# A change to a kernel

A Trainium2 kernel in Tile for eight cores. Each change is traced through the code before it is run; then its result is given, and at the end why.

## The inputs

From the reference program:

~~~python
D_MODEL = 1024
BATCH = 1
SEQ = 512
DEPTH = 1
MIX_WIDTH = D_MODEL
ATTN_WIDTH = D_MODEL // 2
HGRN_WIDTH = MIX_WIDTH - ATTN_WIDTH
DIFF_HEADS = 4
DIFF_VDIM = ATTN_WIDTH // DIFF_HEADS
DIFF_QK = DIFF_VDIM // 2
Q_BLOCK = 128
HGRN_HEADS = 4
HGRN_DIM = HGRN_WIDTH // HGRN_HEADS
HGRN_CHUNK = 64
PEER_HEADS = 8
N_KEYS = 128
N_EXPERTS = N_KEYS * N_KEYS
PEER_TOPK = 16
PEER_QDIM = 256
PEER_QHALF = PEER_QDIM // 2
PEER_TOKEN_BLOCK = 128
N_MOD = 6
EPS = 1e-6
SPLIT_SIZES = [DIFF_HEADS * 2 * DIFF_QK, DIFF_HEADS * 2 * DIFF_QK, ATTN_WIDTH,
               HGRN_WIDTH, HGRN_WIDTH, HGRN_WIDTH, HGRN_WIDTH]
IN_COLS = sum(SPLIT_SIZES)
SPLIT_POINTS = [int(v) for v in np.cumsum(SPLIT_SIZES)[:-1]]
kernel_name = "hybrid_diffattn_hgrn2_peer_block"
_drawn_inputs = setup_float32
def setup_float32(seed: int = 0) -> dict:
    key = jax.random.key(0)
    ks = jax.random.split(key, 20)
    f32 = jnp.float32
    D = D_MODEL
    nrm = lambda k, shp, s: jax.random.normal(k, shp, f32) * s
    gain = lambda k, shp: 1.0 + 0.02 * jax.random.normal(k, shp, f32)
    return {
        "x": nrm(ks[0], (BATCH, SEQ, D), 1.0),
        "c": nrm(ks[1], (BATCH, D), 1.0),
        "w_ada": nrm(ks[2], (DEPTH, D, N_MOD * D), 0.5 * D ** -0.5),
        "b_ada": nrm(ks[3], (DEPTH, N_MOD * D), 0.02),
        "g_pre_mix": gain(ks[4], (DEPTH, D)),
        "g_post_mix": gain(ks[5], (DEPTH, D)),
        "g_pre_ffn": gain(ks[6], (DEPTH, D)),
        "g_post_ffn": gain(ks[7], (DEPTH, D)),
        "w_in": nrm(ks[8], (DEPTH, D, IN_COLS), D ** -0.5),
        "lam_qk": nrm(ks[9], (DEPTH, 4, DIFF_QK), 0.1),
        "g_diff_sub": gain(ks[10], (DEPTH, DIFF_VDIM)),
        "lb_theta": nrm(ks[11], (DEPTH + 1, HGRN_WIDTH), 0.1),
        "g_hgrn_out": gain(ks[12], (DEPTH, HGRN_DIM)),
        "w_out": nrm(ks[13], (DEPTH, MIX_WIDTH, D), MIX_WIDTH ** -0.5),
        "w_pq": nrm(ks[14], (DEPTH, D, PEER_HEADS * PEER_QDIM), D ** -0.5),
        "sub_keys": nrm(ks[15], (DEPTH, PEER_HEADS, 2, N_KEYS, PEER_QHALF), PEER_QHALF ** -0.5),
        "expert_u": nrm(ks[16], (DEPTH, N_EXPERTS, D), D ** -0.5),
        "expert_v": nrm(ks[17], (DEPTH, N_EXPERTS, D), D ** -0.5),
    }
def setup_float32(seed=0):
    import zlib
    import numpy as np
    out = dict(_drawn_inputs(seed))
    spreads = {}
    factors = {'g_post_ffn': 8.0, 'lam_qk': 3.484, 'lb_theta': 4.566, 'g_hgrn_out': 3.08}
    for name, (base, spread) in spreads.items():
        noise = np.random.default_rng([zlib.crc32(name.encode()), seed]).standard_normal(out[name].shape)
        drawn = base * np.exp(spread * noise) if base else spread * noise
        out[name] = __import__('jax').numpy.asarray(drawn.astype(out[name].dtype))
    for name, factor in factors.items():
        out[name] = (out[name] * factor).astype(out[name].dtype)
    return out
def setup_inputs():
    return {k: jnp.asarray(v).astype(jnp.bfloat16) for k, v in setup_float32(0).items()}
~~~

## The kernel

This version passes the check below. Parts that the changes do not touch are left out, as marked.

~~~python
import contextlib
import ml_dtypes
import numpy as np
import concourse.bass as bass
import concourse.tile as tile
from concourse import mybir
from concourse.kernels.custom_comms.mesh import tile_mesh_einops_device
F32 = mybir.dt.float32
BF = mybir.dt.bfloat16
U32 = mybir.dt.uint32
U8 = mybir.dt.uint8
F16 = mybir.dt.float16
F32R = mybir.dt.float32r
ET = mybir.EngineType
ACTF = mybir.ActivationFunctionType
ALU = mybir.AluOpType
AX = mybir.AxisListType
GRP = [list(range(8))]
ALL = ("core_a", "core_b", "hbm")
LNEXP = "natural_log_exp_and_others"
EPS = 1e-6
def input_shard_spec():
    return {
        "c": (None, ALL),
        "w_ada": (None, ALL, None),
        "lb_theta": (None, ("core_b", "hbm")),
        "expert_u": (None, ALL, None),
        "expert_v": (None, ALL, None),
    }
def _consts():
    p = np.arange(128)
    ident = np.eye(128, dtype=np.float32)
    iota = np.broadcast_to(np.arange(128, dtype=np.float32), (128, 128))
    causal = np.where(p[None, :] > p[:, None], np.float32(-1e30), np.float32(0))
    blk = (p[:, None] // 8 == p[None, :] // 8).astype(np.float32)
    s, t = (p % 32)[:, None], np.arange(32)[None, :]
    diag = (s == t).astype(np.float32)
    masks = [((s // (2 * m) == t // (2 * m)) & ((s // m) % 2 == 0) & ((t // m) % 2 == 1)).astype(np.float32) for m in (1, 2, 4, 8, 16)]
    return np.concatenate([ident, iota, causal, blk, diag] + masks, axis=1).astype(ml_dtypes.bfloat16)
def kernel(tc, ins, outs):
    nc = tc.nc
    V, S, G, T = nc.vector, nc.scalar, nc.gpsimd, nc.tensor
    PS = bass.MemoryType.PSUM
    out = outs[0]
    def mm(o, l, r, start, stop, **kw):
        T.matmul(o, lhsT=l, rhs=r, start=start, stop=stop, **kw)
    def tt(eng, o, a, b, op):
        eng.tensor_tensor(out=o, in0=a, in1=b, op=op)
    def ts(eng, o, i, s1, op0, s2=None, op1=None):
        kw = {} if op1 is None else {"op1": op1}
        eng.tensor_scalar(out=o, in0=i, scalar1=s1, scalar2=s2, op0=op0, **kw)
    def act(o, i, f, **kw):
        S.activation(out=o, in_=i, func=f, **kw)
    def cp(eng, o, i):
        if eng is S:
            S.activation(out=o, in_=i, func=ACTF.Copy)
        else:
            eng.tensor_copy(out=o, in_=i)
    MUL, ADD, SUB = ALU.mult, ALU.add, ALU.subtract
    pid_sp = nc.sync.partition_id()
    pid = nc.partition_id()
    pid4 = pid // 4
    with contextlib.ExitStack() as es:
        cst = es.enter_context(tc.tile_pool(name="cst", bufs=1))
        psp = es.enter_context(tc.tile_pool(name="psp", bufs=1, space=PS))
        banks = [psp.tile([128, 512], F32, name=f"bk{i}") for i in range(8)]
        def bk(i):
            return banks[i][:]
        def bkb(i):
            return banks[i][:].bitcast(BF)
        es.enter_context(tc.manual_schedule(engines={ET.PE, ET.Activation, ET.DVE, ET.SP}))
        ctab = nc.inline_tensor(_consts(), name="ctab")
        cbf = cst.tile([128, 704], BF, name="cbf")
        identb = cbf[:, 0:128]
        iotab = cbf[:, 128:256]
        causb = cbf[:, 256:384]
        identf = cst.tile([128, 128], F32, name="identf")
        blkones = cst.tile([128, 128], F32, name="blkones")
        lmask = cst.tile([128, 5, 32], U8, name="lmask")
        onesr = cst.tile([128, 128], F32R, name="onesr")
        onesf = cst.tile([128, 128], F32, name="onesf")
        epsb = cst.tile([128, 1], F32, name="epsb")
        mhalf = cst.tile([128, 4], F32, name="mhalf")
        vecs = cst.tile([128, 84], F32, name="vecs")
        mod = cst.tile([128, 48], F32, name="mod")
        A1 = cst.tile([128, 8], F32, name="A1")
        G1 = cst.tile([128, 8], F32, name="G1")
        A2 = cst.tile([128, 8], F32, name="A2")
        G2 = cst.tile([128, 8], F32, name="G2")
        lam = cst.tile([128, 1], F32, name="lam")
        lbc = cst.tile([128, 5], F32, name="lbc")
        UT = cst.tile([128, 8, 2048], BF, name="UT")
        keyT = cst.tile([128, 16, 128], BF, name="keyT")
        xoT = cst.tile([128, 8, 64], F32, name="xoT")
        x1T = cst.tile([128, 8, 64], F32, name="x1T")
        qhl = cst.tile([128, 16, 2, 64], BF, name="qhl")
        h2hl = cst.tile([128, 2, 8, 64], BF, name="h2hl")
        h2all = cst.tile([128, 8, 8, 64], BF, name="h2all")
        x1t = cst.tile([128, 4, 128], F32, name="x1t")
        G2t = cst.tile([128, 128], F32, name="G2t")
        wout = cst.tile([128, 8, 1024], BF, name="wout")
        wpq = cst.tile([128, 8, 2048], BF, name="wpq")
        tm = cst.tile([128, 5, 128], F32, name="tm")
# ... lines 104 to 106 left out
        V.tensor_copy(out=onesr[:], in_=onesf[:])
        with contextlib.ExitStack() as ea:
            pa = ea.enter_context(tc.tile_pool(name="pa", bufs=1))
            wz = pa.tile([128, 128], BF, name="wz")
            G.memset(wz[:], 0.0)
            cc = pa.tile([128, 1], BF, name="cc")
            wada = pa.tile([128, 6144], BF, name="wada")
            xt = pa.tile([128, 4, 1024], BF, name="xt")
            rows = pa.tile([84, 128], BF, name="rows")
            lqb = pa.tile([128, 4, 64], BF, name="lqb")
            win = pa.tile([128, 8, 4, 128], BF, name="win")
            xo = pa.tile([64, 1024], BF, name="xo")
            keys = pa.tile([128, 16, 128], BF, name="keys")
            mp_a = pa.tile([128, 16], F32, name="mp_a")
            mp_b = pa.tile([128, 32], F32, name="mp_b")
            cs = pa.tile([128, 8, 64], F16, name="cs")
            cr = pa.tile([128, 8, 64], F16, name="cr")
            dma, dma2 = nc.sync.dma_start, nc.scalar.dma_start
            dma(out=cc[:], in_=ins["c"][:, :].rearrange("o p -> p o"))
            dma2(out=cbf[:, 0:256], in_=ctab[:, 0:256])
            S.preload_act_table_set("exp_and_others")
            for i in range(2):
                dma(out=wada[:, 1024 * i:1024 * i + 1024], in_=ins["w_ada"][0, :, 1024 * i:1024 * i + 1024])
            for i in range(4):
                (dma2 if i % 2 else dma)(out=xt[:, i, :], in_=ins["x"][0, i * 128:(i + 1) * 128, :])
            col0 = (pid_sp % 4) * 128 + (pid_sp // 4) * 1536
            def load_win(j):
                dma(out=win[:, :, j, :], in_=ins["w_in"][0, :, bass.ds(col0 + j * 512, 128)].rearrange("(k p) c -> p k c", p=128))
# ... lines 135 to 142 left out
            cf = pa.tile([128, 4], F32, name="cf")
            chl = pa.tile([128, 2], BF, name="chl")
# ... lines 145 to 150 left out
            V.tensor_copy(out=identf[:], in_=identb)
            def modcols(ps, lo, js):
                for j in js:
                    mm(ps[:, j, :], wada[:, (lo + j) * 128:(lo + j + 1) * 128], chl[:], True, True)
            def modsum(mr, lo, n):
                V.tensor_reduce(out=mod[:, lo:lo + n], in_=mr[:].rearrange("p r f -> p f r"), axis=AX.X, op=ADD)
                tt(V, mod[:, lo:lo + n], mod[:, lo:lo + n], vecs[:, lo:lo + n], ADD)
            def warm(n):
                for _ in range(n):
                    mm(bk(7)[:, 384:512], wz[:], wz[:], True, True)
# ... lines 161 to 165 left out
            mr_a = pa.tile([128, 8, 16], F32, name="mr_a")
            tile_mesh_einops_device(tc, mr_a[:], mp_a[:], repeat="R P F -> S P R F", replica_groups=GRP)
            uq = [pa.tile([128, 2, 1024], BF, name="uq", bufs=4) for _ in range(8)]
            def load_u(i):
                dma(out=uq[i][:], in_=ins["expert_u"][0, 256 * i:256 * i + 256, :].rearrange("(b p) d -> p b d", p=128))
            V.tensor_copy(out=win[0:1, 0, 1, 0:1], in_=mp_a[0:1, 0:1])
# ... lines 172 to 177 left out
            for i in range(2):
                dma(out=wout[:, 4 * i:4 * i + 4, :], in_=ins["w_out"][0, 512 * i:512 * i + 512, :].rearrange("(k p) d -> p k d", p=128))
            def load_pq(i):
                dma(out=wpq[:, :, 512 * i:512 * i + 512], in_=ins["w_pq"][0, :, 512 * i:512 * i + 512].rearrange("(k p) d -> p k d", p=128))
            dma(out=keys[:], in_=ins["sub_keys"][0, :, :, :, :].rearrange("h j n d -> n (h j) d"))
            dma(out=xo[:], in_=ins["x"][0, bass.ds(pid_sp * 64, 64), :])
            load_pq(0)
            ssq = pa.tile([128, 4], F32, name="ssq")
            rst = pa.tile([128, 4], F32, name="rst")
            sqj = pa.tile([128, 1024], BF, name="sqj")
            dgh = pa.tile([128, 4, 128], BF, name="dgh")
            dgl = pa.tile([128, 4, 128], BF, name="dgl")
            sqv = pa.tile([128, 1024], BF, name="sqv")
            for i in range(4):
                if i % 2:
                    V.scalar_tensor_tensor(out=sqv[:], in0=xt[:, i, :], scalar=1.0, in1=xt[:, i, :], op0=MUL, op1=MUL, accum_out=ssq[:, i:i + 1])
                else:
                    act(sqj[:], xt[:, i, :], ACTF.Square, accum_out=ssq[:, i:i + 1])
            act(rst[:], ssq[:], ACTF.Ln, scale=1.0 / 1024, bias=epsb[:])
            act(rst[:], rst[:], ACTF.Exp, scale=-0.5)
            for i in range(4):
                ts(V, dgh[:, i, :], identf[:], rst[:, i:i + 1], MUL)
            for i in range(4):
                V.scalar_tensor_tensor(out=dgl[:, i, :], in0=identf[:], scalar=rst[:, i:i + 1], in1=dgh[:, i, :], op0=MUL, op1=SUB)
            vps = bkb(5)[:, 0:84]
            T.transpose(vps, rows[:], identb[:84, :84])
            V.tensor_copy(out=vecs[:], in_=vps)
            XB = (0, 1, 2, 3, 6, 7, 0, 1)
            def xtr(k, i):
                o = bk(XB[k])[:, i * 128:(i + 1) * 128]
                mm(o, xt[:, i, k * 128:(k + 1) * 128], dgh[:, i, :], True, False)
                mm(o, xt[:, i, k * 128:(k + 1) * 128], dgl[:, i, :], False, True)
# ... lines 210 to 214 left out
            hh = pa.tile([128, 8, 512], F16, name="hh")
# ... lines 216 to 225 left out
            for k in range(8):
                mm(bk(7), win[:, k, 3, :], hh[:, k, :], k == 0, k == 7)
            for i in range(4):
                for k in range(8):
                    mm(bk(6)[:, i * 128:(i + 1) * 128], hh[:, k, i * 128:(i + 1) * 128], win[:, k, 2, :], k == 0, k == 7)
            lqp = pa.tile([128, 2, 64], F32, name="lqp")
            lqs = pa.tile([128, 2], F32, name="lqs")
# ... lines 233 to 250 left out
            gate = pa.tile([128, 512], F32, name="gate")
            vv = pa.tile([128, 4, 128], F32, name="vv")
            def utr(e, bank, eng):
                up = bkb(bank).rearrange("p (a b) -> p a b", b=128)
                for k in range(8):
                    T.transpose(up[:, k, :], uq[e // 2][:, e % 2, k * 128:(k + 1) * 128], identb)
                cp(eng, UT[:, :, e * 128:(e + 1) * 128], up)
            xf32 = xt[:].rearrange("p a b -> p (a b)").bitcast(F32)
            hf32 = hh[:].rearrange("p a b -> p (a b)").bitcast(F32)
            with tc.If(pid4 < 1) as cmp:
                with contextlib.ExitStack() as e3:
                    sa = e3.enter_context(tc.tile_pool(name="sa", bufs=2))
                    sb1 = e3.enter_context(tc.tile_pool(name="sb1", bufs=1))
                    kT = sb1.tile([128, 512], F32, name="kT")
                    qT = sb1.tile([128, 512], F32, name="qT")
                    V.tensor_copy(out=kT[:], in_=bk(5))
                    cp(S, qT[:], bk(4))
                    aT = sb1.tile([128, 4, 512], F32, name="aT")
                    eo = sb1.tile([128, 1024], F32, name="eo")
                    def scores(q):
                        nk = (q + 1) * 128
                        for j in range(2):
                            s = bk(2 * (q % 2) + j)
                            l = qT[64 * j:64 * j + 64, q * 128:nk]
                            if q:
                                mm(s[:, :nk - 128], l, kT[64 * j:64 * j + 64, :nk - 128], True, True)
                            mm(s[:, nk - 128:nk], l, kT[64 * j:64 * j + 64, nk - 128:nk], True, False)
                            mm(s[:, nk - 128:nk], identb, causb, False, True)
                    def soft_a(q):
                        nk = (q + 1) * 128
                        st = sa.tile([128, 8], F32, name="st")
                        e = (eo[:] if q % 2 else xf32[:, 0:1024]).rearrange("p (a b) -> p a b", a=2)
                        for j in range(2):
                            s = bk(2 * (q % 2) + j)
                            V.tensor_reduce(out=st[:, j:j + 1], in_=s[:, :nk], axis=AX.X, op=ALU.max)
                            ts(V, st[:, 2 + j:3 + j], st[:, j:j + 1], -0.125, MUL)
                            act(e[:, j, :nk], s[:, :nk], ACTF.Exp, scale=0.125, bias=st[:, 2 + j:3 + j], accum_out=st[:, 4 + j:5 + j])
                        return st, e
                    def soft_b(q, st, e):
                        nk = (q + 1) * 128
                        V.reciprocal(out=st[:, 6:8], in_=st[:, 4:6])
                        tt(V, st[:, 7:8], st[:, 7:8], lam[:], MUL)
                        ts(V, e[:, 0, :nk], e[:, 0, :nk], st[:, 6:7], MUL)
                        V.scalar_tensor_tensor(out=e[:, 1, :nk], in0=e[:, 1, :nk], scalar=st[:, 7:8], in1=e[:, 0, :nk], op0=MUL, op1=ADD)
                    def atrans(q, e):
                        tp = bk(4 + q % 2).rearrange("p (a b) -> p a b", b=128)
                        for k in range(q + 1):
                            T.transpose(tp[:, k, :], e[:, 1, k * 128:(k + 1) * 128], identf[:])
                        cp(S, aT[:, 0:q + 1, q * 128:(q + 1) * 128], tp[:, 0:q + 1, :])
                    scores(0)
                    scores(1)
                    cp(S, vv[:].rearrange("p a b -> p (a b)"), bk(6))
                    V.tensor_copy(out=gate[:], in_=onesf[:, 0:1].to_broadcast([128, 512]))
                    ts(V, gate[:], gate[:], vecs[:, 82:83], MUL, 0.8, MUL)
                    psB = bk(7)[:, 0:64].rearrange("p (a b) -> p a b", b=2)
                    modcols(psB, 16, range(0, 32))
                    se = [soft_a(0)]
                    V.tensor_reduce(out=mp_b[:], in_=psB, axis=AX.X, op=ADD)
                    for q in range(4):
                        if q < 3:
                            se.append(soft_a(q + 1))
                        soft_b(q, *se[q])
                        utr(2 * q, 6, V)
                        utr(2 * q + 1, 7, S)
                        atrans(q, se[q][1])
                        if q + 2 < 4:
                            scores(q + 2)
                    for i in range(4):
                        for k in range(i + 1):
                            mm(bk(0)[:, i * 128:(i + 1) * 128], vv[:, k, :], aT[:, k, i * 128:(i + 1) * 128], k == 0, k == i)
            with cmp.Else():
                with contextlib.ExitStack() as e3:
                    sb1 = e3.enter_context(tc.tile_pool(name="sh", bufs=1))
                    def ht(nm, n=512):
                        return sb1.tile([128, n], F32, name=nm)
                    th, fT, tq, tg, gg = (ht(n) for n in ("th", "fT", "tq", "tg", "gg"))
                    QA = [ht(f"QA{h}", 256) for h in range(2)]
                    KB = [ht(f"KB{h}", 256) for h in range(2)]
# ... lines 329 to 332 left out
                    H = [slice(0, 256), slice(256, 512)]
                    act(th[:], bk(5), ACTF.Tanh, scale=0.5)
                    act(tq[:], bk(4), ACTF.Tanh, scale=0.5)
                    ts(V, fT[:], th[:], lbc[:, 1:2], MUL, lbc[:, 2:3], ADD)
                    for h in range(2):
# ... lines 338 to 346 left out
                    while m < 128:
# ... lines 348 to 351 left out
                        m *= 2
                    def upd(m, hf, last=False):
                        nb = 128 // m
                        qv = QA[hf][:].rearrange("p (n two m) -> p n two m", two=2, m=m)
                        kv = KB[hf][:].rearrange("p (n two m) -> p n two m", two=2, m=m)
                        tv = Ts[m][:].rearrange("p (h n two) -> p h n two", h=2, two=2)[:, hf]
                        tt(V, qv[:, :, 1, :], qv[:, :, 1, :], tv[:, :, 0:1].to_broadcast([128, nb, m]), MUL)
                        tt(V, kv[:, :, 0, :], kv[:, :, 0, :], tv[:, :, 1:2].to_broadcast([128, nb, m]), MUL)
                    def diagmm(bank, hf, rhs):
                        o = bk(bank)[:, 0:64].rearrange("p (i t) -> p i t", t=32)
                        for i in range(2):
                            for j in range(4):
                                sl = slice(i * 128 + 32 * j, i * 128 + 32 * j + 32)
                                mm(o[32 * j:32 * j + 32, i, :], KB[hf][:, sl], rhs[:, sl], True, True, tile_position=(0, 32 * j))
                        return o
                    psB = bk(5)[:, 64:128].rearrange("p (a b) -> p a b", b=2)
                    filler = [lambda e=e: utr(e, 6 + e % 2, S) for e in range(8)]
                    def fill(n=1):
                        for _ in range(n):
                            if filler:
                                filler.pop(0)()
                    def sdv(hf):
                        return Sd[hf][:].rearrange("p (a b) -> p a b", a=2)
# ... lines 375 to 377 left out
                    for lev in range(5):
# ... lines 379 to 385 left out
                        if lev == 3:
                            V.tensor_reduce(out=mp_b[:], in_=psB, axis=AX.X, op=ADD)
                        fill()
                    for hf in range(2):
# ... lines 390 to 420 left out
                    V.scalar_tensor_tensor(out=gate[:], in0=tg[:], scalar=1.0, in1=gg[:], op0=ADD, op1=MUL)
                    ts(V, gate[:], gate[:], vecs[:, 83:84], MUL, 0.5, MUL)
                    fill(20)
                    for i in range(4):
                        for k in range(i + 1):
                            mm(bk(0)[:, i * 128:(i + 1) * 128], vv[:, k, :], So[:, k, i * 128:(i + 1) * 128], k == 0, k == i)
            S.preload_act_table_set(LNEXP)
            sq = pa.tile([128, 512], F32R, name="sq")
            rs = hf32[:, 0:512]
            go = hf32[:, 512:1024]
            for h in range(2):
                sl = slice(256 * h, 256 * h + 256)
                act(sq[:, sl], bk(0)[:, sl], ACTF.Square)
                tt(V, go[:, sl], gate[:, sl], bk(0)[:, sl], MUL)
                mm(bk(1 + h)[:, 0:256], onesr[:], sq[:, sl], True, True)
            for h in range(2):
                sl = slice(256 * h, 256 * h + 256)
                act(rs[:, sl], bk(1 + h)[:, 0:256], ACTF.Ln, scale=1.0 / 128, bias=epsb[:])
                act(rs[:, sl], rs[:, sl], ACTF.Exp, scale=-0.5)
                tt(V, cs[:].rearrange("p r t -> p (r t)")[:, sl], go[:, sl], rs[:, sl], MUL)
            tile_mesh_einops_device(tc, cr[:], cs[:], rearrange="R P S F -> S P R F", replica_groups=GRP)
            mr_b = pa.tile([128, 8, 32], F32, name="mr_b")
            tile_mesh_einops_device(tc, mr_b[:], mp_b[:], repeat="R P F -> S P R F", replica_groups=GRP, stream="b")
            V.tensor_copy(out=wpq[0:1, 0, 512:513], in_=cs[0:1, 0, 0:1])
            for i in range(4, 8):
                load_u(i)
            for i in range(1, 4):
                load_pq(i)
# ... lines 449 to 452 left out
            for i in range(2):
                kp = bkb(2 + i).rearrange("p (a b) -> p a b", b=128)
                for j in range(8):
                    T.transpose(kp[:, j, :], keys[:, 8 * i + j, :], identb)
                cp(S if i else V, keyT[:, 8 * i:8 * i + 8, :], kp)
            modsum(mr_b, 16, 32)
            tt(V, G1[:], mod[:, 16:24], vecs[:, 56:64], MUL)
            V.scalar_tensor_tensor(out=A2[:], in0=mod[:, 32:40], scalar=1.0, in1=vecs[:, 64:72], op0=ADD, op1=MUL)
            tt(V, G2[:], mod[:, 40:48], vecs[:, 72:80], MUL)
            yp = bk(0).rearrange("p (a b) -> p a b", b=64)
            for d in range(8):
                for k in range(8):
                    mm(yp[:, d, :], wout[:, k, d * 128:(d + 1) * 128], cr[:, k, :], k == 0, k == 7)
            sq2 = pa.tile([128, 8, 64], F32R, name="sq2")
            r2 = pa.tile([128, 64], F32, name="r2")
            r3 = pa.tile([128, 64], F32, name="r3")
            t1 = hf32[:, 1024:1536].rearrange("p (a b) -> p a b", b=64)
            def bc8(a):
                return a.unsqueeze(2).to_broadcast([128, 8, 64])
            def colnorm(src, bank, r):
                mm(bk(bank), onesr[:], sq2[:].rearrange("p a b -> p (a b)"), True, True)
                V.tensor_reduce(out=r[:], in_=bk(bank).rearrange("p (a b) -> p b a", b=64), axis=AX.X, op=ADD)
                act(r[:], r[:], ACTF.Ln, scale=1.0 / 1024, bias=epsb[:])
                act(r[:], r[:], ACTF.Exp, scale=-0.5)
            act(sq2[:], yp, ACTF.Square)
            tt(V, t1, yp, bc8(G1[:]), MUL)
            colnorm(None, 1, r2)
            utr(8, 6, S)
            utr(9, 7, S)
            tt(V, t1, t1, r2[:].unsqueeze(1).to_broadcast([128, 8, 64]), MUL)
            tt(V, x1T[:], t1, xoT[:], ADD)
            act(sq2[:], x1T[:], ACTF.Square)
            tt(V, t1, x1T[:], bc8(A2[:]), MUL)
            colnorm(None, 2, r3)
            utr(10, 6, S)
            utr(11, 7, S)
            tt(V, t1, t1, r3[:].unsqueeze(1).to_broadcast([128, 8, 64]), MUL)
            sh2 = bc8(mod[:, 24:32])
            tt(V, h2hl[:, 0, :, :], t1, sh2, ADD)
            tile_mesh_einops_device(tc, h2all[:].rearrange("p r k t -> p r (k t)"), h2hl[:, 0, :, :].rearrange("p k t -> p (k t)"), repeat="R P F -> S P R F", replica_groups=GRP)
            tt(V, t1, t1, h2hl[:, 0, :, :], SUB)
            tt(V, h2hl[:, 1, :, :], t1, sh2, ADD)
# ... lines 495 to 505 left out
            for i in range(4):
                cp(S, tm[:, i, :].rearrange("p (t k) -> p t k", k=8), x1T[:, :, i * 16:(i + 1) * 16].rearrange("p k t -> p t k"))
            cp(S, tm[:, 4, :].rearrange("p (t k) -> p t k", k=8), G2[:].unsqueeze(1).to_broadcast([128, 16, 8]))
        with contextlib.ExitStack() as ep:
            pb = ep.enter_context(tc.tile_pool(name="pb", bufs=1))
            pw = ep.enter_context(tc.tile_pool(name="pw", bufs=2))
            VV = pb.tile([128, 16, 1024], BF, name="VV")
# ... lines 513 to 519 left out
            for c in range(2):
# ... lines 521 to 528 left out
                ss = pw.tile([128, 2, 2, 128], F32, name="ss")
                cp(S, ss[:], sp)
                Ss.append(ss)
            def dense_a(b):
                ap_ = bk((0, 1, 4)[b % 3])
                for k in range(8):
                    mm(ap_, UT[:, k, b * 128:(b + 1) * 128], h2all[:, :, k, :], k == 0, k == 7)
                act(Ag[:, b, :, :], ap_.rearrange("p (r t) -> p r t", t=64), ACTF.Gelu)
            def select_a(c):
                ss = Ss[c]
                v16 = pw.tile([128, 2, 2, 16], F32, name="v16")
                i16 = pw.tile([128, 2, 2, 16], U32, name="i16")
                s2 = pw.tile([128, 2, 2, 128], F32, name="s2", bufs=1)
# ... lines 542 to 550 left out
                cand = pw.tile([128, 2, 256], F32, name="cand", bufs=1)
                cand2 = pw.tile([128, 2, 256], F32, name="cand2", bufs=1)
                ts_ = pw.tile([128, 2, 16], F32, name="ts_")
                pos = pw.tile([128, 2, 16], U32, name="pos")
# ... lines 555 to 562 left out
                gt = pw.tile([128, 2, 16], F32, name="gt", bufs=1)
# ... lines 564 to 570 left out
                ib = pw.tile([128, 2, 2, 16], BF, name="ib")
                V.tensor_copy(out=ib[:], in_=i16[:])
                return gt, pos, ib
            def select_b(st):
                gt, pos, ib = st
                act(gt[:], gt[:], ACTF.Tanh, scale=0.5)
                qn = pw.tile([128, 3, 32], F32, name="qn")
                ab = pw.tile([128, 2, 32], U32, name="ab")
                abf = pw.tile([128, 2, 32], BF, name="abf")
# ... lines 580 to 583 left out
                eq = pw.tile([128, 2, 32, 16], BF, name="eq", bufs=1)
# ... lines 585 to 590 left out
                gu = pw.tile([128, 2, 16], F32, name="gu", bufs=1)
                gz = pw.tile([128, 2], F32, name="gz")
# ... lines 593 to 598 left out
                qt = pw.tile([128, 3, 32], F32, name="qt")
                V.transpose(out=qt[:].rearrange("p a b -> p (a b)"), in_=qn[:].rearrange("p a b -> p (a b)"))
                qp2 = pw.tile([128, 2, 32, 2], BF, name="qp2")
                V.tensor_copy(out=qp2[:], in_=qt[:, 0:2, :].unsqueeze(3).to_broadcast([128, 2, 32, 2]))
                gp2 = pw.tile([128, 32, 2], BF, name="gp2")
# ... lines 604 to 606 left out
            def onehots(qg, h):
                qp2, gp2 = qg
                oh = []
                for x in range(2):
                    o = pw.tile([128, 16, 128], BF, name=f"oh{x}")
                    ov = o[:].rearrange("p t (a b) -> p t a b", b=2)
                    tt(V, ov, iob, qp2[:, x, 16 * h:16 * h + 16, :].unsqueeze(2).to_broadcast([128, 16, 64, 2]), ALU.is_equal)
                    if x == 0:
                        tt(V, ov, ov, gp2[:, 16 * h:16 * h + 16, :].unsqueeze(2).to_broadcast([128, 16, 64, 2]), MUL)
                    oh.append(o)
                return oh
            def gates(oh, tix):
                Gs = wof[:, 2048 * (tix % 2):2048 * (tix % 2) + 2048].rearrange("p (i t) -> p i t", t=16)
                for t4 in range(4):
                    gp = bk(2 + t4 % 2).rearrange("p (t i) -> p t i", i=128)
                    for t in range(4):
                        mm(gp[:, t, :], oh[1][:, t4 * 4 + t, :], oh[0][:, t4 * 4 + t, :], True, True)
                    cp(S, Gs[:, :, t4 * 4:t4 * 4 + 4].rearrange("p i t -> p t i"), gp)
                Gr = wof[:, 4096 + 2048 * (tix % 2):4096 + 2048 * (tix % 2) + 2048].rearrange("p (r i t) -> p r i t", i=16, t=16)
                tile_mesh_einops_device(tc, Gr.rearrange("p r i t -> p r (i t)"), Gs.rearrange("p (s i) t -> p s (i t)", s=8), rearrange="R P S F -> S P R F", replica_groups=GRP, stream="g")
                return Gr
            def weights(Gr, tix, eng):
                Wc = wpf[:, 8192 + 2048 * tix:8192 + 2048 * tix + 2048].rearrange("p (b r t) -> p b r t", r=8, t=16)
                for q in range(4):
                    sl = slice(4 * q, 4 * q + 4)
                    tt(eng, Wc[:, sl, :, :], Gr[:, :, sl, :].rearrange("p r b t -> p b r t"), Ag[:, sl, :, 16 * tix:16 * tix + 16], MUL)
                return Wc
            def outmm(Wc, pr, d):
                for b in range(16):
                    mm(bk(2 * pr + d), Wc[:, b, :, :], VV[:, b, 512 * d:512 * d + 512], b == 0, b == 15)
            def outsend(pr):
                ys = pw.tile([128, 8, 128], BF, name="ys")
                cp(S, ys[:, 0:4, :].rearrange("p a b -> p (a b)"), bk(2 * pr))
                V.tensor_copy(out=ys[:, 4:8, :].rearrange("p a b -> p (a b)"), in_=bk(2 * pr + 1))
                yr = pw.tile([128, 8, 128], BF, name="yr")
                tile_mesh_einops_device(tc, yr[:], ys[:], rearrange="R (S a) b c -> S (a b) R c", replica_groups=GRP)
                return yr
            def final(yr, tix):
# ... lines 645 to 647 left out
                st2 = pw.tile([128, 2], F32, name="st2")
                jk = pw.tile([128, 128], F32, name="jk")
# ... lines 650 to 654 left out
                fo = pw.tile([128, 128], F32, name="fo")
                V.scalar_tensor_tensor(out=fo[:], in0=yp2, scalar=st2[:, 1:2], in1=G2t[:], op0=MUL, op1=MUL)
                fb = pw.tile([128, 128], BF, name="fb")
                tt(V, fb[:], fo[:], x1t[:, tix, :], ADD)
                fr = pw.tile([128, 8, 128], BF, name="fr")
# ... lines 660 to 708 left out
~~~

## The check

Each version is built for the chip and then run in the instruction-level simulator with its race detector on. The run must end, and the outputs must be finite and agree with the reference within bounds. A version can fail by a data race, a semaphore race, a deadlock, NaN or inf, wrong values, a read of memory that it has not written, or a refusal by the build. The simulator fills memory that was never written with NaN and refuses most reads of bytes that still belong to an earlier tile. Tile gives a tile its slot at its first write; tiles of one tag take their slots in the order in which the code first writes them, while other ready work may be reordered; a deadlock over slots is found when the kernel is built.

## Change 1, to the kernel above

~~~diff
--- before.py
+++ after.py
@@ -92,7 +92,7 @@
         UT = cst.tile([128, 8, 2048], BF, name="UT")
         keyT = cst.tile([128, 16, 128], BF, name="keyT")
         xoT = cst.tile([128, 8, 64], F32, name="xoT")
-        x1T = cst.tile([128, 8, 64], F32, name="x1T")
+        x1T = [cst.tile([128, 8, 32], F32, name=f"x1T{h}") for h in range(2)]
         qhl = cst.tile([128, 16, 2, 64], BF, name="qhl")
         h2hl = cst.tile([128, 2, 8, 64], BF, name="h2hl")
         h2all = cst.tile([128, 8, 8, 64], BF, name="h2all")
@@ -125,10 +125,10 @@
             dma(out=cc[:], in_=ins["c"][:, :].rearrange("o p -> p o"))
             dma2(out=cbf[:, 0:256], in_=ctab[:, 0:256])
             S.preload_act_table_set("exp_and_others")
+            for i in range(4):
+                (dma2 if i % 2 else dma)(out=xt[:, i, :], in_=ins["x"][0, i * 128:(i + 1) * 128, :])
             for i in range(2):
                 dma(out=wada[:, 1024 * i:1024 * i + 1024], in_=ins["w_ada"][0, :, 1024 * i:1024 * i + 1024])
-            for i in range(4):
-                (dma2 if i % 2 else dma)(out=xt[:, i, :], in_=ins["x"][0, i * 128:(i + 1) * 128, :])
             col0 = (pid_sp % 4) * 128 + (pid_sp // 4) * 1536
             def load_win(j):
                 dma(out=win[:, :, j, :], in_=ins["w_in"][0, :, bass.ds(col0 + j * 512, 128)].rearrange("(k p) c -> p k c", p=128))
@@ -182,6 +182,8 @@
             dma(out=keys[:], in_=ins["sub_keys"][0, :, :, :, :].rearrange("h j n d -> n (h j) d"))
             dma(out=xo[:], in_=ins["x"][0, bass.ds(pid_sp * 64, 64), :])
             load_pq(0)
+            load_u(4)
+            load_u(5)
             ssq = pa.tile([128, 4], F32, name="ssq")
             rst = pa.tile([128, 4], F32, name="rst")
             sqj = pa.tile([128, 1024], BF, name="sqj")
@@ -195,10 +197,11 @@
                     act(sqj[:], xt[:, i, :], ACTF.Square, accum_out=ssq[:, i:i + 1])
             act(rst[:], ssq[:], ACTF.Ln, scale=1.0 / 1024, bias=epsb[:])
             act(rst[:], rst[:], ACTF.Exp, scale=-0.5)
-            for i in range(4):
-                ts(V, dgh[:, i, :], identf[:], rst[:, i:i + 1], MUL)
-            for i in range(4):
-                V.scalar_tensor_tensor(out=dgl[:, i, :], in0=identf[:], scalar=rst[:, i:i + 1], in1=dgh[:, i, :], op0=MUL, op1=SUB)
+            for i0 in (0, 2):
+                for i in (i0, i0 + 1):
+                    ts(V, dgh[:, i, :], identf[:], rst[:, i:i + 1], MUL)
+                for i in (i0, i0 + 1):
+                    V.scalar_tensor_tensor(out=dgl[:, i, :], in0=identf[:], scalar=rst[:, i:i + 1], in1=dgh[:, i, :], op0=MUL, op1=SUB)
             vps = bkb(5)[:, 0:84]
             T.transpose(vps, rows[:], identb[:84, :84])
             V.tensor_copy(out=vecs[:], in_=vps)
@@ -223,11 +226,13 @@
                 if k < 2:
                     for i in range(4):
                         xtr(k + 6, i)
-            for k in range(8):
-                mm(bk(7), win[:, k, 3, :], hh[:, k, :], k == 0, k == 7)
-            for i in range(4):
+            def proj_g():
                 for k in range(8):
-                    mm(bk(6)[:, i * 128:(i + 1) * 128], hh[:, k, i * 128:(i + 1) * 128], win[:, k, 2, :], k == 0, k == 7)
+                    mm(bk(7), win[:, k, 3, :], hh[:, k, :], k == 0, k == 7)
+            def proj_v():
+                for i in range(4):
+                    for k in range(8):
+                        mm(bk(6)[:, i * 128:(i + 1) * 128], hh[:, k, i * 128:(i + 1) * 128], win[:, k, 2, :], k == 0, k == 7)
             lqp = pa.tile([128, 2, 64], F32, name="lqp")
             lqs = pa.tile([128, 2], F32, name="lqs")
             tt(V, lbc[:, 0:1], vecs[:, 80:81], vecs[:, 81:82], SUB)
@@ -257,68 +262,7 @@
                 cp(eng, UT[:, :, e * 128:(e + 1) * 128], up)
             xf32 = xt[:].rearrange("p a b -> p (a b)").bitcast(F32)
             hf32 = hh[:].rearrange("p a b -> p (a b)").bitcast(F32)
-            with tc.If(pid4 < 1) as cmp:
-                with contextlib.ExitStack() as e3:
-                    sa = e3.enter_context(tc.tile_pool(name="sa", bufs=2))
-                    sb1 = e3.enter_context(tc.tile_pool(name="sb1", bufs=1))
-                    kT = sb1.tile([128, 512], F32, name="kT")
-                    qT = sb1.tile([128, 512], F32, name="qT")
-                    V.tensor_copy(out=kT[:], in_=bk(5))
-                    cp(S, qT[:], bk(4))
-                    aT = sb1.tile([128, 4, 512], F32, name="aT")
-                    eo = sb1.tile([128, 1024], F32, name="eo")
-                    def scores(q):
-                        nk = (q + 1) * 128
-                        for j in range(2):
-                            s = bk(2 * (q % 2) + j)
-                            l = qT[64 * j:64 * j + 64, q * 128:nk]
-                            if q:
-                                mm(s[:, :nk - 128], l, kT[64 * j:64 * j + 64, :nk - 128], True, True)
-                            mm(s[:, nk - 128:nk], l, kT[64 * j:64 * j + 64, nk - 128:nk], True, False)
-                            mm(s[:, nk - 128:nk], identb, causb, False, True)
-                    def soft_a(q):
-                        nk = (q + 1) * 128
-                        st = sa.tile([128, 8], F32, name="st")
-                        e = (eo[:] if q % 2 else xf32[:, 0:1024]).rearrange("p (a b) -> p a b", a=2)
-                        for j in range(2):
-                            s = bk(2 * (q % 2) + j)
-                            V.tensor_reduce(out=st[:, j:j + 1], in_=s[:, :nk], axis=AX.X, op=ALU.max)
-                            ts(V, st[:, 2 + j:3 + j], st[:, j:j + 1], -0.125, MUL)
-                            act(e[:, j, :nk], s[:, :nk], ACTF.Exp, scale=0.125, bias=st[:, 2 + j:3 + j], accum_out=st[:, 4 + j:5 + j])
-                        return st, e
-                    def soft_b(q, st, e):
-                        nk = (q + 1) * 128
-                        V.reciprocal(out=st[:, 6:8], in_=st[:, 4:6])
-                        tt(V, st[:, 7:8], st[:, 7:8], lam[:], MUL)
-                        ts(V, e[:, 0, :nk], e[:, 0, :nk], st[:, 6:7], MUL)
-                        V.scalar_tensor_tensor(out=e[:, 1, :nk], in0=e[:, 1, :nk], scalar=st[:, 7:8], in1=e[:, 0, :nk], op0=MUL, op1=ADD)
-                    def atrans(q, e):
-                        tp = bk(4 + q % 2).rearrange("p (a b) -> p a b", b=128)
-                        for k in range(q + 1):
-                            T.transpose(tp[:, k, :], e[:, 1, k * 128:(k + 1) * 128], identf[:])
-                        cp(S, aT[:, 0:q + 1, q * 128:(q + 1) * 128], tp[:, 0:q + 1, :])
-                    scores(0)
-                    scores(1)
-                    cp(S, vv[:].rearrange("p a b -> p (a b)"), bk(6))
-                    V.tensor_copy(out=gate[:], in_=onesf[:, 0:1].to_broadcast([128, 512]))
-                    ts(V, gate[:], gate[:], vecs[:, 82:83], MUL, 0.8, MUL)
-                    psB = bk(7)[:, 0:64].rearrange("p (a b) -> p a b", b=2)
-                    modcols(psB, 16, range(0, 32))
-                    se = [soft_a(0)]
-                    V.tensor_reduce(out=mp_b[:], in_=psB, axis=AX.X, op=ADD)
-                    for q in range(4):
-                        if q < 3:
-                            se.append(soft_a(q + 1))
-                        soft_b(q, *se[q])
-                        utr(2 * q, 6, V)
-                        utr(2 * q + 1, 7, S)
-                        atrans(q, se[q][1])
-                        if q + 2 < 4:
-                            scores(q + 2)
-                    for i in range(4):
-                        for k in range(i + 1):
-                            mm(bk(0)[:, i * 128:(i + 1) * 128], vv[:, k, :], aT[:, k, i * 128:(i + 1) * 128], k == 0, k == i)
-            with cmp.Else():
+            with tc.If(pid4 > 0) as cmp:
                 with contextlib.ExitStack() as e3:
                     sb1 = e3.enter_context(tc.tile_pool(name="sh", bufs=1))
                     def ht(nm, n=512):
@@ -331,6 +275,8 @@
                     So = xf32.rearrange("p (a b) -> p a b", a=4)
                     G.memset(So, 0.0)
                     H = [slice(0, 256), slice(256, 512)]
+                    proj_g()
+                    proj_v()
                     act(th[:], bk(5), ACTF.Tanh, scale=0.5)
                     act(tq[:], bk(4), ACTF.Tanh, scale=0.5)
                     ts(V, fT[:], th[:], lbc[:, 1:2], MUL, lbc[:, 2:3], ADD)
@@ -365,7 +311,7 @@
                                 mm(o[32 * j:32 * j + 32, i, :], KB[hf][:, sl], rhs[:, sl], True, True, tile_position=(0, 32 * j))
                         return o
                     psB = bk(5)[:, 64:128].rearrange("p (a b) -> p a b", b=2)
-                    filler = [lambda e=e: utr(e, 6 + e % 2, S) for e in range(8)]
+                    filler = [lambda e=e: utr(e, 6 + e % 2, S) for e in range(4)]
                     def fill(n=1):
                         for _ in range(n):
                             if filler:
@@ -385,7 +331,8 @@
                             modcols(psB, 16, range(16 * lev - 16, 16 * lev))
                         if lev == 3:
                             V.tensor_reduce(out=mp_b[:], in_=psB, axis=AX.X, op=ADD)
-                        fill()
+                        if lev != 1:
+                            fill()
                     for hf in range(2):
                         o4 = bk(2 * hf).rearrange("p (i t) -> p i t", t=128)
                         for i in range(2):
@@ -420,32 +367,106 @@
                         cp(S if i else V, So[:, i, 256:512], bk(4 + i)[:, 128:384])
                     V.scalar_tensor_tensor(out=gate[:], in0=tg[:], scalar=1.0, in1=gg[:], op0=ADD, op1=MUL)
                     ts(V, gate[:], gate[:], vecs[:, 83:84], MUL, 0.5, MUL)
-                    fill(20)
                     for i in range(4):
                         for k in range(i + 1):
-                            mm(bk(0)[:, i * 128:(i + 1) * 128], vv[:, k, :], So[:, k, i * 128:(i + 1) * 128], k == 0, k == i)
+                            mm(bk(1 + i // 2)[:, (i % 2) * 128:(i % 2) * 128 + 128], vv[:, k, :], So[:, k, i * 128:(i + 1) * 128], k == 0, k == i)
+            with cmp.Else():
+                with contextlib.ExitStack() as e3:
+                    sa = e3.enter_context(tc.tile_pool(name="sa", bufs=2))
+                    sb1 = e3.enter_context(tc.tile_pool(name="sb1", bufs=1))
+                    kT = sb1.tile([128, 512], F32, name="kT")
+                    qT = sb1.tile([128, 512], F32, name="qT")
+                    V.tensor_copy(out=kT[:], in_=bk(5))
+                    cp(S, qT[:], bk(4))
+                    aT = sb1.tile([128, 4, 512], F32, name="aT")
+                    eo = sb1.tile([128, 1024], F32, name="eo")
+                    def scores(q):
+                        nk = (q + 1) * 128
+                        for j in range(2):
+                            s = bk(2 * (q % 3) + j)
+                            l = qT[64 * j:64 * j + 64, q * 128:nk]
+                            if q:
+                                mm(s[:, :nk - 128], l, kT[64 * j:64 * j + 64, :nk - 128], True, True)
+                            mm(s[:, nk - 128:nk], l, kT[64 * j:64 * j + 64, nk - 128:nk], True, False)
+                            mm(s[:, nk - 128:nk], identb, causb, False, True)
+                    def soft_a(q):
+                        nk = (q + 1) * 128
+                        st = sa.tile([128, 8], F32, name="st")
+                        e = (eo[:] if q % 2 else xf32[:, 0:1024]).rearrange("p (a b) -> p a b", a=2)
+                        for j in range(2):
+                            s = bk(2 * (q % 3) + j)
+                            V.tensor_reduce(out=st[:, j:j + 1], in_=s[:, :nk], axis=AX.X, op=ALU.max)
+                            ts(V, st[:, 2 + j:3 + j], st[:, j:j + 1], -0.125, MUL)
+                            act(e[:, j, :nk], s[:, :nk], ACTF.Exp, scale=0.125, bias=st[:, 2 + j:3 + j], accum_out=st[:, 4 + j:5 + j])
+                        return st, e
+                    def soft_b(q, st, e):
+                        nk = (q + 1) * 128
+                        V.reciprocal(out=st[:, 6:8], in_=st[:, 4:6])
+                        tt(V, st[:, 7:8], st[:, 7:8], lam[:], MUL)
+                        ts(V, e[:, 0, :nk], e[:, 0, :nk], st[:, 6:7], MUL)
+                        V.scalar_tensor_tensor(out=e[:, 1, :nk], in0=e[:, 1, :nk], scalar=st[:, 7:8], in1=e[:, 0, :nk], op0=MUL, op1=ADD)
+                    def atrans(q, e):
+                        tp = bk(6).rearrange("p (a b) -> p a b", b=128)
+                        for k in range(q + 1):
+                            T.transpose(tp[:, k, :], e[:, 1, k * 128:(k + 1) * 128], identf[:])
+                        cp(S, aT[:, 0:q + 1, q * 128:(q + 1) * 128], tp[:, 0:q + 1, :])
+                    def ut(e, eng):
+                        utr(e, 7, eng)
+                    scores(0)
+                    scores(1)
+                    proj_v()
+                    scores(2)
+                    se = [soft_a(0)]
+                    cp(S, vv[:].rearrange("p a b -> p (a b)"), bk(6))
+                    se.append(soft_a(1))
+                    soft_b(0, *se[0])
+                    psB = bk(7)[:, 0:64].rearrange("p (a b) -> p a b", b=2)
+                    modcols(psB, 16, range(0, 16))
+                    atrans(0, se[0][1])
+                    scores(3)
+                    se.append(soft_a(2))
+                    soft_b(1, *se[1])
+                    modcols(psB, 16, range(16, 32))
+                    atrans(1, se[1][1])
+                    V.tensor_reduce(out=mp_b[:], in_=psB, axis=AX.X, op=ADD)
+                    se.append(soft_a(3))
+                    soft_b(2, *se[2])
+                    ut(0, S)
+                    atrans(2, se[2][1])
+                    ut(1, V)
+                    soft_b(3, *se[3])
+                    ut(2, S)
+                    V.tensor_copy(out=gate[:], in_=onesf[:, 0:1].to_broadcast([128, 512]))
+                    ts(V, gate[:], gate[:], vecs[:, 82:83], MUL, 0.8, MUL)
+                    atrans(3, se[3][1])
+                    ut(3, V)
+                    po = (bk(1), bk(2))
+                    for i in range(4):
+                        for k in range(i + 1):
+                            mm(po[i // 2][:, (i % 2) * 128:(i % 2) * 128 + 128], vv[:, k, :], aT[:, k, i * 128:(i + 1) * 128], k == 0, k == i)
             S.preload_act_table_set(LNEXP)
             sq = pa.tile([128, 512], F32R, name="sq")
             rs = hf32[:, 0:512]
             go = hf32[:, 512:1024]
             for h in range(2):
                 sl = slice(256 * h, 256 * h + 256)
-                act(sq[:, sl], bk(0)[:, sl], ACTF.Square)
-                tt(V, go[:, sl], gate[:, sl], bk(0)[:, sl], MUL)
-                mm(bk(1 + h)[:, 0:256], onesr[:], sq[:, sl], True, True)
+                act(sq[:, sl], bk(1 + h)[:, 0:256], ACTF.Square)
+                tt(V, go[:, sl], gate[:, sl], bk(1 + h)[:, 0:256], MUL)
+                mm(bk(3 + h)[:, 0:256], onesr[:], sq[:, sl], True, True)
             for h in range(2):
                 sl = slice(256 * h, 256 * h + 256)
-                act(rs[:, sl], bk(1 + h)[:, 0:256], ACTF.Ln, scale=1.0 / 128, bias=epsb[:])
+                act(rs[:, sl], bk(3 + h)[:, 0:256], ACTF.Ln, scale=1.0 / 128, bias=epsb[:])
                 act(rs[:, sl], rs[:, sl], ACTF.Exp, scale=-0.5)
                 tt(V, cs[:].rearrange("p r t -> p (r t)")[:, sl], go[:, sl], rs[:, sl], MUL)
             tile_mesh_einops_device(tc, cr[:], cs[:], rearrange="R P S F -> S P R F", replica_groups=GRP)
             mr_b = pa.tile([128, 8, 32], F32, name="mr_b")
             tile_mesh_einops_device(tc, mr_b[:], mp_b[:], repeat="R P F -> S P R F", replica_groups=GRP, stream="b")
             V.tensor_copy(out=wpq[0:1, 0, 512:513], in_=cs[0:1, 0, 0:1])
-            for i in range(4, 8):
-                load_u(i)
-            for i in range(1, 4):
-                load_pq(i)
+            load_pq(1)
+            load_u(6)
+            load_u(7)
+            load_pq(2)
+            load_pq(3)
             xop = bkb(7)[:, 0:512].rearrange("p (a b) -> p a b", b=64)
             for k in range(8):
                 T.transpose(xop[:, k, :], xo[:, k * 128:(k + 1) * 128], identb[:64, :64])
@@ -455,6 +476,8 @@
                 for j in range(8):
                     T.transpose(kp[:, j, :], keys[:, 8 * i + j, :], identb)
                 cp(S if i else V, keyT[:, 8 * i:8 * i + 8, :], kp)
+            for e in range(4, 8):
+                utr(e, (5, 6)[e % 2], S if e % 2 else V)
             modsum(mr_b, 16, 32)
             tt(V, G1[:], mod[:, 16:24], vecs[:, 56:64], MUL)
             V.scalar_tensor_tensor(out=A2[:], in0=mod[:, 32:40], scalar=1.0, in1=vecs[:, 64:72], op0=ADD, op1=MUL)
@@ -463,35 +486,45 @@
             for d in range(8):
                 for k in range(8):
                     mm(yp[:, d, :], wout[:, k, d * 128:(d + 1) * 128], cr[:, k, :], k == 0, k == 7)
-            sq2 = pa.tile([128, 8, 64], F32R, name="sq2")
-            r2 = pa.tile([128, 64], F32, name="r2")
-            r3 = pa.tile([128, 64], F32, name="r3")
-            t1 = hf32[:, 1024:1536].rearrange("p (a b) -> p a b", b=64)
-            def bc8(a):
-                return a.unsqueeze(2).to_broadcast([128, 8, 64])
-            def colnorm(src, bank, r):
-                mm(bk(bank), onesr[:], sq2[:].rearrange("p a b -> p (a b)"), True, True)
-                V.tensor_reduce(out=r[:], in_=bk(bank).rearrange("p (a b) -> p b a", b=64), axis=AX.X, op=ADD)
-                act(r[:], r[:], ACTF.Ln, scale=1.0 / 1024, bias=epsb[:])
-                act(r[:], r[:], ACTF.Exp, scale=-0.5)
-            act(sq2[:], yp, ACTF.Square)
-            tt(V, t1, yp, bc8(G1[:]), MUL)
-            colnorm(None, 1, r2)
+            sh2 = mod[:, 24:32]
+            def bch(a):
+                return a.unsqueeze(2).to_broadcast([128, 8, 32])
+            def bcr(a):
+                return a[:].unsqueeze(1).to_broadcast([128, 8, 32])
+            sqh = [pa.tile([128, 8, 32], F32R, name=f"sqh{h}") for h in range(2)]
+            rh = [pa.tile([128, 32], F32, name=f"rh{h}") for h in range(2)]
+            th_ = [pa.tile([128, 8, 32], F32, name=f"th{h}") for h in range(2)]
+            t2h = [pa.tile([128, 8, 32], F32, name=f"t2h{h}") for h in range(2)]
+            T32 = [slice(0, 32), slice(32, 64)]
+            def rsum(bank0):
+                for h in range(2):
+                    mm(bk(bank0 + h)[:, 0:256], onesr[:], sqh[h][:].rearrange("p a b -> p (a b)"), True, True)
+                for h in range(2):
+                    V.tensor_reduce(out=rh[h][:], in_=bk(bank0 + h)[:, 0:256].rearrange("p (a b) -> p b a", b=32), axis=AX.X, op=ADD)
+                    act(rh[h][:], rh[h][:], ACTF.Ln, scale=1.0 / 1024, bias=epsb[:])
+                    act(rh[h][:], rh[h][:], ACTF.Exp, scale=-0.5)
+            for h in range(2):
+                act(sqh[h][:], yp[:, :, T32[h]], ACTF.Square)
+            for h in range(2):
+                tt(V, th_[h][:], yp[:, :, T32[h]], bch(G1[:]), MUL)
+            rsum(1)
             utr(8, 6, S)
+            for h in range(2):
+                tt(V, th_[h][:], th_[h][:], bcr(rh[h]), MUL)
+                tt(V, x1T[h][:], th_[h][:], xoT[:, :, T32[h]], ADD)
+                act(sqh[h][:], x1T[h][:], ACTF.Square)
+                tt(G, t2h[h][:], x1T[h][:], bch(A2[:]), MUL)
             utr(9, 7, S)
-            tt(V, t1, t1, r2[:].unsqueeze(1).to_broadcast([128, 8, 64]), MUL)
-            tt(V, x1T[:], t1, xoT[:], ADD)
-            act(sq2[:], x1T[:], ACTF.Square)
-            tt(V, t1, x1T[:], bc8(A2[:]), MUL)
-            colnorm(None, 2, r3)
-            utr(10, 6, S)
-            utr(11, 7, S)
-            tt(V, t1, t1, r3[:].unsqueeze(1).to_broadcast([128, 8, 64]), MUL)
-            sh2 = bc8(mod[:, 24:32])
-            tt(V, h2hl[:, 0, :, :], t1, sh2, ADD)
+            rsum(3)
+            utr(10, 5, S)
+            for h in range(2):
+                tt(V, t2h[h][:], t2h[h][:], bcr(rh[h]), MUL)
+                tt(V, h2hl[:, 0, :, T32[h]], t2h[h][:], bch(sh2), ADD)
             tile_mesh_einops_device(tc, h2all[:].rearrange("p r k t -> p r (k t)"), h2hl[:, 0, :, :].rearrange("p k t -> p (k t)"), repeat="R P F -> S P R F", replica_groups=GRP)
-            tt(V, t1, t1, h2hl[:, 0, :, :], SUB)
-            tt(V, h2hl[:, 1, :, :], t1, sh2, ADD)
+            utr(11, 6, S)
+            for h in range(2):
+                tt(V, t2h[h][:], t2h[h][:], h2hl[:, 0, :, T32[h]], SUB)
+                tt(V, h2hl[:, 1, :, T32[h]], t2h[h][:], bch(sh2), ADD)
             for c4 in range(4):
                 qp = bk(c4 % 2)[:, 0:256].rearrange("p (a b) -> p a b", b=64)
                 for j in range(4):
@@ -504,7 +537,7 @@
                 tt(V, qhl[:, c4 * 4:c4 * 4 + 4, 1, :], qp, qhl[:, c4 * 4:c4 * 4 + 4, 0, :], SUB)
                 utr(12 + c4, 6 + c4 % 2, S if c4 % 2 else V)
             for i in range(4):
-                cp(S, tm[:, i, :].rearrange("p (t k) -> p t k", k=8), x1T[:, :, i * 16:(i + 1) * 16].rearrange("p k t -> p t k"))
+                cp(S, tm[:, i, :].rearrange("p (t k) -> p t k", k=8), x1T[i // 2][:, :, (i % 2) * 16:(i % 2) * 16 + 16].rearrange("p k t -> p t k"))
             cp(S, tm[:, 4, :].rearrange("p (t k) -> p t k", k=8), G2[:].unsqueeze(1).to_broadcast([128, 16, 8]))
         with contextlib.ExitStack() as ep:
             pb = ep.enter_context(tc.tile_pool(name="pb", bufs=1))
~~~

### Trace

1. The diff, in order.
 - `x1T`: one [128,8,64] tile becomes two [128,8,32] tiles.
 - The `xt` loads move ahead of the `wada` loads.
 - `load_u(4)` and `load_u(5)` are added after `load_pq(0)`, before the `If`; tag `uq`, `bufs=4`.
 - The `dgh`/`dgl` loops run in pairs.
 - The bank 7 and bank 6 projections become `proj_g` and `proj_v`.
 - The `If` is inverted (`pid4 > 0`): HGRN first, attention in `Else`, scores over banks 0-5, transposes in bank 6, `ut` in bank 7.
 - `filler` shrinks to 4, level 1 has no fill, and `fill(20)` goes.
 - Mixer outputs move to banks 1 and 2, their sums to banks 3 and 4.
 - The late loads become pq1, u6, u7, pq2, pq3.
 - `utr(4..7)` move after the `keyT` transposes, banks 5 and 6.
 - The post-mix norm is split in halves with new tiles `sqh`, `rh`, `th_`, `t2h`; one multiply goes to `G`.
 - The `tm` copies index `x1T[i // 2]`.

2. `x1T`. Writer: `tt(V, x1T[h][:], ...)`. Readers: Square, the `G` multiply and the `tm` copy. For i = 0 the copy reads `x1T[0]` tokens 0-15, for i = 1 tokens 16-31, for i = 3 `x1T[1]` tokens 16-31, which are tokens 48-63 of the old tile. The map is exact.

3. `dgh`/`dgl`. Pair 0 writes dgh 0,1 and then dgl 0,1; pair 2 does the same for 2,3. Each dgl reads its own dgh after the write. The values are unchanged.

4. Projections. HGRN calls both before it reads banks 5 and 4 for `th` and `tq`. Attention calls only `proj_v`; its gate is built from `onesf` and never reads bank 7. The `hh` bytes are overwritten through `rs` only after the `If`, so both branches read `hh` in time.

5. Attention banks, by hand.
 - scores(0): banks 0,1; scores(1): 2,3; scores(2): 4,5; scores(3): 0,1 again. Banks 4 and 5 held q and k, but both copies to SBUF are written before scores(2).
 - scores(3) follows soft_a(0), the last reader of banks 0,1.
 - Probability buffers: soft_a(2) rewrites `xf32` after atrans(0); soft_a(3) rewrites `eo` after atrans(1).
 - `st`, two slots: st 2 comes after soft_b(0), st 3 after soft_b(1).
 - Bank 6 holds v until `cp(S, vv...)`, which precedes atrans(0). Bank 7 holds `psB` until the reduce into `mp_b`, which precedes `ut(0, S)`.
 - Output: bank 1 was last read by soft_a(3), bank 2 by soft_a(1).
 Every reuse has its reader written earlier, so access tracking supplies the waits.

6. Accumulation. In `scores`, `start` comes again in one bank on new columns after the first group is complete. The Trainium skill says that `first_mm` clears bits and not data, so the finished columns stand. The output groups for i = 0,1 in bank 1 run one after the other likewise.

7. Filler. Levels 0, 2, 3, 4 pop entries 0, 1, 2, 3: all four, so dropping `fill(20)` leaves none behind. Both branches thus run `utr(0..3)`, which read exactly `uq[0]` and `uq[1]`.

8. Slots of `uq`. There are eight tiles on four slots, so `uq[4]` needs the slot of one of `uq[0..3]`, and `uq[5]` that of another; the first to be released here are `uq[0]` and `uq[1]`. The first write of `uq[4]` is now `load_u(4)`, on the sync queue, ahead of `with tc.If(pid4 > 0) as cmp:`. A slot is freed only when all accessors of the earlier tile are done. The accessors of `uq[0]` are its load and `utr(0)`, `utr(1)`, which stand inside the `If`, in both branches. Previously `load_u(4)` stood after the `If`, when `utr(0..7)` had all been issued. Can the load be placed at its new position?

9. Following that. SP is among the engines of `manual_schedule`, so its instructions keep the written order: load_pq(0), load_u(4), load_u(5), then the conditional. A Tile conditional is scheduled as one discrete unit; nothing inside can be interleaved with what is outside. `load_u(4)` therefore either precedes the whole unit or follows it. Preceding needs a slot that only the inside releases. Following contradicts SP's written order if SP takes part in the conditional. `pid = nc.partition_id()` is taken without naming an engine, unlike `pid_sp = nc.sync.partition_id()`, which points to a condition evaluated on every engine. The cycle is: load_u(4) waits for the release of `uq[0]`, the release waits for `utr(1)`, that waits for the `If` unit, and the unit waits for SP to pass load_u(4). All four slots are held by `uq[0..3]`, so no other slot exists. An `If` that leaves SP out would open it.

10. `load_u(6)` and `load_u(7)` have the same shape outside any conditional: they precede `utr(4..7)`, the readers of `uq[2]` and `uq[3]`. Here PE, ACT and DVE can run on while SP waits. The transposes there need `keys`, `xo` and earlier loads, and no later SP load. That one can resolve by itself.

11. `G` multiply: `t2h`, `x1T` and `A2` are all fp32 in SBUF, so no PSUM operand reaches GpSimd. The later Vector reads of `t2h` are tracked.

12. Norm banks. `yp` is bank 0; rsum(1) uses banks 1,2 and rsum(3) banks 3,4. utr(8..11) use 6, 7, 5, 6. Each half sums its eight 32-token groups from 256 columns, which is right.

13. Space. The new tiles take 2048 + 256 + 2048 + 2048 = 6400 bytes against 2560 removed, a growth of 3840. The printed `cst` and `pa` tiles come to about 195,000 bytes with it, and attention adds about 16,450, under 212,992. The HGRN branch has at least 14,336 plus tiles in left-out lines (329 to 332 and after), so its total cannot be formed. A refusal for space stays possible.

14. Weighing. The attention and norm rewrites close. The fault ranked first is the write of `uq[4]` ahead of the conditional holding the last readers of the slot it needs: a cycle over slots, on every schedule, found when the kernel is built. Space in the HGRN branch is second and cannot be counted. The forecast is a deadlock.

Verdict before the run: it deadlocks (chance of passing: 27 in 100).

### Result

The version was refused by the build.

~~~text
ValueError: Not enough space for pool "sh" with 18.5 kb per partition, max_allocated=0 in MemoryType.SB. There was 14.90625 kb per partition left
Pool allocated at kernel.py:323
~~~

## Trying a fix

Step 13 left this open: pool "sh" asks 18.5 kb, 14.90625 kb remain, and growth is 3.75 kb. `th_`/`t2h` take 4 kb; dead `hf32` columns 1024 to 2047 hold them without touching the split. Steps 8 and 9 show another fault, `load_u(4)`/`load_u(5)` before the `If`; both move behind it.

~~~diff
--- before.py
+++ after.py
@@ -183,6 +183,4 @@
             dma(out=xo[:], in_=ins["x"][0, bass.ds(pid_sp * 64, 64), :])
             load_pq(0)
-            load_u(4)
-            load_u(5)
             ssq = pa.tile([128, 4], F32, name="ssq")
             rst = pa.tile([128, 4], F32, name="rst")
@@ -446,4 +444,6 @@
                             mm(po[i // 2][:, (i % 2) * 128:(i % 2) * 128 + 128], vv[:, k, :], aT[:, k, i * 128:(i + 1) * 128], k == 0, k == i)
             S.preload_act_table_set(LNEXP)
+            load_u(4)
+            load_u(5)
             sq = pa.tile([128, 512], F32R, name="sq")
             rs = hf32[:, 0:512]
@@ -494,6 +494,6 @@
             sqh = [pa.tile([128, 8, 32], F32R, name=f"sqh{h}") for h in range(2)]
             rh = [pa.tile([128, 32], F32, name=f"rh{h}") for h in range(2)]
-            th_ = [pa.tile([128, 8, 32], F32, name=f"th{h}") for h in range(2)]
-            t2h = [pa.tile([128, 8, 32], F32, name=f"t2h{h}") for h in range(2)]
+            th_ = [hf32[:, 1024 + 256 * h:1280 + 256 * h].rearrange("p (a b) -> p a b", b=32) for h in range(2)]
+            t2h = [hf32[:, 1536 + 256 * h:1792 + 256 * h].rearrange("p (a b) -> p a b", b=32) for h in range(2)]
             T32 = [slice(0, 32), slice(32, 64)]
             def rsum(bank0):
~~~

The patch returns 4 kb, so 18.90625 kb stand against the 18.5 kb of "sh". The four views are disjoint and lie past `rs` and `go`; `hh` has no reader after the `If`. With `uq[4]` and `uq[5]` first written behind the `If`, their slots are free by then. `load_u(6)` and `load_u(7)` wait only for transposes that need no later load. What remains is the left-out HGRN code and its bank reuse, which leaves a moderate risk. Chance of passing: 77 in 100.

The patched version passed the check.

The patch cures the space fault for the check: the build accepts it, and the run ends with values in bounds (it was not run on a chip). Moving `load_u(4)` and `load_u(5)` gives up only their place in the code ahead of the conditional, where all four slots were still held by `uq[0..3]`. No run tested that hunk alone, so the fault that the try says steps 8 and 9 "show" is not proven. "no reader after the `If`" holds for the printed lines; lines 449 to 452 are left out.

## Why change 1 failed

The deciding rule comes from the message and the code: while a pool is open, its whole size is unavailable to a pool opened later, even where its tiles are first written after that pool closes. `pa` is open through both arms. Before the change `t1` was a view of `hf32` and took no bytes, so HGRN fitted with 160 to spare. The attention arm, 16,448 bytes against 15,264, would not have fitted either.

On a chip. The build refuses this version, so no program exists and nothing reaches a chip.

The trace in hindsight. Step 13 went wrong: "come to about 195,000 bytes with it, and attention adds about 16,450, under 212,992". The total was estimated, although it fell within 5 KiB of the limit. Summed in bytes, the printed `cst` tiles give 113,884 and the printed `pa` tiles 83,454, together 197,338. Adding attention's 16,448 gives 213,786, which is about 1,000 over the limit of about 212,800 before any padding. The printed lines alone therefore refuse the version. For HGRN the printed 14,336 left only about 1,200 bytes, and `Ts` and `Sd` were still uncounted. The growth of 3840 was correct.

Step 14 ranked space second and called the slot cycle certain. Steps 8 and 9 infer that cycle from `load_u(4)` standing before the conditional and from SP taking part in it, which step 9 itself left conditional. The build stopped on space, so no run showed the cycle, and it remains only likely. The patched version does not have it: `load_u(4)` and `load_u(5)` stand after both arms.

To carry over. When a change adds tiles to a pool, add up in bytes all the pools that are open together, for each arm of a branch apart, and compare each sum with the limit. The new tiles count even if they are first written after the branch, and tiles in lines left out come on top of the printed ones.
